# A change to a kernel

A Trainium2 kernel in raw Bass. Each change is traced through the code before it is run; then its result is given, and at the end why.

## The inputs

From the reference program:

~~~python
D_MODEL = 1024
BATCH = 1
SEQ = 256
DEPTH = 2
N_MIXERS = 2
N_ATTN_LAYERS = (DEPTH + 1) // 2
N_POOL_LAYERS = DEPTH // 2
N_HEADS = 16
QK_NOPE_DIM = 64
QK_ROPE_DIM = 32
V_HEAD_DIM = 64
Q_LORA_RANK = 256
KV_LORA_RANK = 128
ROPE_THETA = 10000.0
Q_BLOCK = 128
POOL_WINDOWS = (2, 4, 8, 16)
N_POOL_GROUPS = 4
POOL_GROUP_DIM = D_MODEL // N_POOL_GROUPS
N_EXPERT_GROUPS = 8
EXPERTS_PER_GROUP = 8
N_EXPERTS = N_EXPERT_GROUPS * EXPERTS_PER_GROUP
TOP_K_IN_GROUP = 2
D_EXPERT = 256
EXPERT_BLOCK = 128
DEEPNORM_ALPHA = (2 * DEPTH) ** 0.25
DEEPNORM_BETA = (8 * DEPTH) ** -0.25
LN_EPS = 1e-5
RMS_EPS = 1e-6
N_MEM = 256
EPS = 1e-6
NEG_INF = -1e30
DIFF_HEADS = 8
DIFF_QK_DIM = 64
DIFF_V_DIM = 2 * DIFF_QK_DIM
DIFF_QK_WIDTH = 2 * DIFF_HEADS * DIFF_QK_DIM
DIFF_WIDTH = DIFF_HEADS * DIFF_V_DIM
DIL_GROUPS = ((128, 1), (512, 4), (2048, 16))
N_DIL_GROUPS = len(DIL_GROUPS)
DIL_HEADS = 4
DIL_HEAD_DIM = 128
DIL_WIDTH = DIL_HEADS * DIL_HEAD_DIM
MEM_HEADS = 4
def setup_inputs(seed=0):
    out = dict(first_inputs(seed))
    for name, value in second_inputs(seed + 1).items():
        if name != "x":
            out[name + "_2"] = value
    return out
def setup_inputs(seed=0):
    import zlib
    import numpy as np
    out = dict(_drawn_inputs(seed))
    spreads = {}
    factors = {'mla_q_norm': 8.0,
     'mla_kv_norm': 8.0,
     'moe_b_grp': 8.0,
     'moe_b_exp': 8.0,
     'g_norm_2': 4.153,
     'diff_lambda_2': 2.995,
     'g_mem_2': 8.0,
     'g_final_2': 2.835}
    for name, (base, spread) in spreads.items():
        noise = np.random.default_rng([zlib.crc32(name.encode()), seed]).standard_normal(out[name].shape)
        drawn = base * np.exp(spread * noise) if base else spread * noise
        out[name] = __import__('jax').numpy.asarray(drawn.astype(out[name].dtype))
    for name, factor in factors.items():
        out[name] = (out[name] * factor).astype(out[name].dtype)
    return out
~~~

## The kernel

This version passes the check below. Parts that the changes do not touch are left out, as marked.

~~~python
from contextlib import ExitStack
import concourse.bass as bass
import numpy as np
from concourse import mybir
F32 = mybir.dt.float32
I32 = mybir.dt.int32
ALU = mybir.AluOpType
ACT = mybir.ActivationFunctionType
X = mybir.AxisListType.X
P = 128
T = 256
TT = T // P
D = 1024
KD = D // P
DEPTH = 2
ALPHA = (2 * DEPTH) ** 0.25
# ... lines 17 to 24 left out
NG, EG = 8, 8
NE = NG * EG
FE = 256
SL = 32
SWEEPS = T // SL
EB = P // SL
GROUPS = NE // EB
UPW = 2 * KD * FE
DNW = FE // P * D
UPS, DNS = 5, 8
RINGW = 24576
# ... lines 36 to 38 left out
LG, LH, HD = 3, 4, 128
DILATION = (1, 4, 16)
MH = 4
CW = 512
# ... lines 43 to 45 left out
GAPS = 2 * T
def bias_constants():
    rel = np.arange(GAPS) - (T - 1)
    half, exact = BUCKETS // 2, BUCKETS // 4
# ... lines 50 to 57 left out
        mask[DH + LH * g:DH + LH * (g + 1)] = np.where(seen, 0.0, NEG)
# ... lines 59 to 66 stand in the diff
             (("br_diff", 1), ("dil", 3), None), (w[18], None, None), (w[19], None, "dil")]
    plan += [(w[22], ("mem", 0), None), (w[23], ("mem", 1), None), (("br_dil", 0), ("mem", 2), None),
# ... lines 69 to 80 left out
TILES = dict(diff=KD, dil=LH, mem=MH, merged=KD)
LAM0 = [0.8 - 0.6 * float(np.exp(-0.3 * l)) for l in range(DEPTH)]
# ... lines 83 to 89 stand in the diff
            n += TURNS[job[0]]
        if after:
            at[after] = n
# ... lines 93 to 99 stand in the diff
    before = (p[:, None] < p[None, :]) * 1.0
# ... lines 101 to 119 left out
def build(nc, a, out):
    ctx = ExitStack()
    with ctx:
# ... lines 123 to 125 left out
        def sem(name):
            if name not in sems:
                sems[name] = ctx.enter_context(nc.semaphore(name))
            return sems[name]
        ps = ctx.enter_context(nc.psum_tensor("ps", [P, 8, 512], F32))
        ring = sb("ring", RINGW)
        x_tm = sb("x_tm", TT * D)[:, :].rearrange("p (t d) -> p t d", t=TT)
        xT = sb("xT", KD * T)[:, :].rearrange("p (k t) -> p k t", k=KD)
        consts = sb("consts", 3 * P + SL + 8 + SWEEPS + TT * T + RH)
        AW = 21888
        arena = sb("arena", AW)
# ... lines 137 to 144 left out
        ident, before, ones, place, falling, sweep_floor, causal, freq = views
        def carve(buf, start, *dims):
            n = int(np.prod(dims))
            v = buf[:, start:start + n]
            if len(dims) == 2:
                v = v.rearrange("p (a b) -> p a b", a=dims[0])
            if len(dims) == 3:
                v = v.rearrange("p (a b c) -> p a b c", a=dims[0], b=dims[1])
            return v
        def places(buf, start, end, *sizes):
            got, at = [], start
            for dims in sizes:
                got.append(carve(buf, at, *dims))
                at += int(np.prod(dims))
            assert at <= end, (at, end)
            return got
        def over(ap, axis, n):
            s = list(ap.shape)
            s.insert(axis, n)
            return ap.unsqueeze(axis).to_broadcast(s)
# ... lines 165 to 181 left out
        acc, Y, hA, sg, hT = places(arena, 0, 2 * TT * D, (TT, D), (D,), (EB, P), (EB, 2 * SL), (EB, 2 * SL))
        (Pm, CT, C, wr, br, lg, E1, E2, A, rank, Gt, tmp) = places(
            arena, 2 * TT * D + 2 * D, DN0, (2, TT * P), (TT * P,), (T,), (KD, NG + NE), (NG + NE,), (TT, NG + NE),
            (TT, NE), (TT, NE), (TT, NE), (TT, NE), (TT, NE), (TT, NE))
        xs = xT.rearrange("p k t -> p (k t)").rearrange("p (b k s) -> p b k s", b=2, k=KD)
        _tiny = [0]
        def tiny_at(*dims):
            v = carve(tiny, _tiny[0], *dims)
            _tiny[0] += int(np.prod(dims))
            assert _tiny[0] <= 640
            return v
# ... lines 193 to 196 left out
        cs = tiny_at(2, TT * RH)
        posf = tiny_at(TT)
# ... lines 199 to 205 stand in the diff
        nswf = tiny_at(4)
        stats = tiny_at(TT, 2 * 6)
# ... lines 208 to 210 left out
        pool_gain, pool_shift = places(gain_slot, 0, DNW, (D,), (D,))
        pool_y = carve(arena, 0, TT, D)
# ... lines 213 to 218 stand in the diff
        bias, mkT, mv = places(ring, tail, RINGW, (LG * LH, TT * T), (MH, T), (TT, MH * HD))
        ZB = KD * D + 0
        dqk, dv, dgt, lqk, lv, lgt, S3, PT3 = places(
            arena, 0, AW, (2 * KD, T), (TT, D), (TT, D), (2 * LG * LH, T), (TT, LG * LH * HD), (TT, LH * HD),
            (LG, TT * T), (LG, TT * T))
# ... lines 224 to 230 stand in the diff
        _tiny[0] = 0
        lam_in = carve(arena, 8192, DEPTH * 4, DQ)
# ... lines 233 to 235 left out
        ssq4 = tiny_at(4)
        ssq16 = tiny_at(DH, TT)
        nmx3, den3, rden3 = tiny_at(4), tiny_at(4), tiny_at(4)
        vare3, rt3, rt4 = tiny_at(16), tiny_at(16), tiny_at(16)
        assert _tiny[0] <= 320
# ... lines 241 to 246 stand in the diff
                self.eng, self.sem, self.n, self.base = eng, sem(name), 0, base
# ... lines 248 to 256 left out
        def chunk_source(l, chunk):
            name, c = chunk
# ... lines 259 to 266 stand in the diff
        def sp_second(sp):
            with sp.Fori(0, DEPTH) as l:
# ... lines 269 to 279 left out
        def pe_second(pe):
            with pe.Fori(0, DEPTH) as l:
                turned = [0]
                def turn_tiles(pairs):
                    n = turned[0]
                    for bank in pairs:
                        pe.wait_ge(sem("turn_taken"), l * NTURN + n + 1)
                        for c, src in enumerate(bank):
                            i = nc.tensor.transpose(ps[:, 5 + n % 2, c * P:(c + 1) * P], src, ident)
                        i.then_inc(sem("turn_full"), 1)
# ... lines 290 to 303 stand in the diff
                            tok = slice(t * P, (t + 1) * P)
# ... lines 305 to 325 left out
                    pe.wait_ge(sem("turn_read"), l * NTURN + turned[0])
# ... lines 327 to 341 left out
                def product(i, half):
# ... lines 343 to 345 left out
# ... lines 346 to 357 stand in the diff
                        t, cc = half // 2, half % 2
                        for k in range(KD // 2):
# ... lines 360 to 366 stand in the diff
                    m.then_inc(sem("bank_full"), 1)
                for i, (chunk, job, after) in enumerate(PLAN):
                    if job:
                        scores(*job, job_n)
                    if chunk[0] in ("br_diff", "br_dil", "br_mem", "w_out"):
                        what = dict(br_diff="diff", br_dil="dil", br_mem="mem", w_out="merged")[chunk[0]]
                        pe.wait_ge(sem("turn_read"), l * NTURN + TURN0[what] + TILES[what] // 2)
# ... lines 374 to 381 left out
                    if after:
                        pe.wait_ge(sem(f"{after}_ready2"), l + 1)
                        src = merged if after == "merged" else gate_of[after]
# ... lines 385 to 387 left out
        def by_feature(name, c):
# ... lines 389 to 404 stand in the diff
                    for dst in dsts:
                        act.wait_ge(sem("turn_full"), l * NTURN + n + 1)
                        src = ps[:, 5 + n % 2, :]
                        if len(dst.shape) == 3:
                            src = src.rearrange("p (a b) -> p a b", a=2)
                        nc.scalar.copy(dst, src).then_inc(sem("turn_read"), 1)
                        act.wait_ge(sem("turn_read"), l * NTURN + n + 1)
# ... lines 412 to 418 stand in the diff
# ... lines 419 to 432 left out
                def take(i, half):
# ... lines 434 to 437 left out
# ... lines 438 to 449 stand in the diff
                    elif 8 <= c < 14:
                        f = 4 * (c - 8) + 2 * half
                        nc.scalar.copy(lqk[:, f:f + 2, :], two).then_inc(taken, 1)
                    elif 14 <= c < 17:
                        nc.scalar.copy(lv[:, half, (c - 14) * CW:(c - 13) * CW], bank).then_inc(taken, 1)
                    elif c == 18:
                        nc.scalar.copy(mqT[:, 2 * half:2 * half + 2, :], two).then_inc(taken, 1)
# ... lines 457 to 485 left out
        def act_root2(act, k, n):
            act.wait_ge(sem("var_ready2"), k)
            nc.scalar.activation(rt3[:, 0:n], vare3[:, 0:n], ACT.Sqrt).then_inc(sem("root_ready2"), 1)
        def inverse_root2(v, ch, var, n, eps, k):
            ch(nc.vector.tensor_scalar(vare3[:, 0:n], var, eps, None, ALU.add))
            v.sem_inc(sem("var_ready2"), 1)
            v.wait_ge(sem("root_ready2"), k)
            ch(nc.vector.reciprocal(rt3[:, 0:n], rt3[:, 0:n]))
            ch(nc.vector.tensor_tensor(rt4[:, 0:n], rt3[:, 0:n], rt3[:, 0:n], ALU.mult))
            ch(nc.vector.tensor_tensor(rt4[:, 0:n], rt4[:, 0:n], vare3[:, 0:n], ALU.mult))
            ch(nc.vector.tensor_scalar(rt4[:, 0:n], rt4[:, 0:n], -0.5, 1.5, ALU.mult, ALU.add))
            ch(nc.vector.tensor_tensor(var, rt3[:, 0:n], rt4[:, 0:n], ALU.mult))
# ... lines 498 to 508 left out
        def dve_second(v):
            with v.Fori(0, DEPTH) as l:
# ... lines 511 to 522 stand in the diff
                v.sem_inc(sem("normed"), 1)
                job_n = 0
                def scale_max(kind, h, J):
                    if kind != "mem" and h == 0:
                        v.wait_ge(sem("bias_in"), (2 * l + (1 if kind == "diff" else 2)) * 32)
                    v.wait_ge(sem("s_full2"), l * NJOB + J + 1)
                    v.wait_ge(sem("turn_full"), l * NTURN + TURN0[(kind, h)])
# ... lines 530 to 630 left out
        def pool_second(pool):
            with pool.Fori(0, DEPTH) as l:
# ... lines 633 to 643 stand in the diff
                            pool.sem_inc(sem("loads_begun"), 1)
                        for t in range(TT):
                            src = bass.AP(gap_bias.tensor, h0 * P * GAPS + T - 1 - t * P, [[GAPS - 1, P], [P * GAPS, nh], [1, T]])
                            pool.dma_start(bias[:, 0:nh, t * T:(t + 1) * T], src).then_inc(sem("bias_in"), 16)
# ... lines 648 to 653 left out
        def load_up(sp, layer, e):
            w, got = up_slots[up_slot(layer, e)], sem(f"up_in{up_slot(layer, e)}")
            n1 = KD * FE
            sp.dma_start(w[:, 0:n1], a["moe_w1"][layer, e].rearrange("(p k) f -> p (k f)", k=KD)).then_inc(got, 16)
            sp.dma_start(w[:, n1:], a["moe_w3"][layer, e].rearrange("(p k) f -> p (k f)", k=KD)).then_inc(got, 16)
# ... lines 659 to 675 left out
                sp.wait_ge(sem("up"), i * NE + e - UPS + 1)
# ... lines 677 to 680 left out
        def load_again(sp, layer, i):
            for e in range(NE):
                sp.wait_ge(sem("up"), i * NE + (max(u for u in range(NE) if u % UPS == e % UPS) + 1 - NE
                                                        if e < UPS else e - UPS + 1))
                load_up(sp, layer, e)
                sp.wait_ge(sem("down"), i * (2 * GROUPS) + (
# ... lines 687 to 692 stand in the diff
# ... lines 693 to 696 left out
            sp.dma_start(pos_i[:, :], a["positions"][0].rearrange("(t p) -> p t", p=P),
# ... lines 698 to 708 stand in the diff
# ... lines 709 to 712 left out
# ... lines 713 to 722 stand in the diff
# ... lines 723 to 728 left out
            done = sp.value_load(nsw_i[0:1, 3:4], min_val=0, max_val=SWEEPS - 1)
# ... lines 730 to 751 stand in the diff
# ... lines 752 to 756 left out
            sp.wait_ge(sem("up"), (nsw + more) * NE)
            sp.sem_inc(sem("ring_free"), 1)
            sp_second(sp)
# ... lines 760 to 766 stand in the diff
                    i = nc.tensor.transpose(ps[:, bank, (k % 2) * T + t * P:(k % 2) * T + (t + 1) * P],
# ... lines 768 to 799 left out
                m.then_inc(sem("up"), 1)
# ... lines 801 to 854 left out
        def pe_route(pe, layer):
            pe.wait_ge(sem("xT_ready"), 4 * (layer + 2))
            pe.wait_ge(sem("route_in"), 64 * (layer + 1))
            for t in range(TT):
                for k in range(KD):
# ... lines 860 to 865 stand in the diff
                    nc.tensor.matmul(ps[:, 1, t * NE:(t + 1) * NE], ones, A[:, 0, :], start=True, stop=False)
# ... lines 867 to 872 left out
        def _(pe):
# ... lines 874 to 882 left out
            for t in range(TT):
                for k in range(KD):
# ... lines 885 to 890 stand in the diff
# ... lines 891 to 896 left out
# ... lines 897 to 903 stand in the diff
# ... lines 904 to 916 left out
                    pe.wait_ge(sem("k_ready"), c - 3)
# ... lines 918 to 924 left out
            for c in range(9):
                if c >= 4:
                    pe.wait_ge(sem("qT_ready"), c - 3)
                for u in range(2):
# ... lines 929 to 931 left out
                    for t in range(TT):
# ... lines 933 to 938 stand in the diff
# ... lines 939 to 981 left out
            for t in range(TT):
                for n in range(2):
                    for k in range(KD):
# ... lines 985 to 994 stand in the diff
# ... lines 995 to 1002 left out
# ... lines 1003 to 1008 stand in the diff
                            i = nc.tensor.matmul(ps[:, 2 * t + n, u * PG:(u + 1) * PG],
# ... lines 1010 to 1015 stand in the diff
# ... lines 1016 to 1019 left out
        def act_experts(act, layer):
            def take_x(i, g):
                if g >= 2:
                    act.wait_ge(sem("up"), i * NE + EB * (g - 1))
# ... lines 1024 to 1029 left out
                act.wait_ge(sem("up"), i * NE + EB * (g + 1))
# ... lines 1031 to 1045 left out
            def take_y(i, g):
                act.wait_ge(sem("down"), i * (2 * GROUPS) + 2 * g + 1)
                nc.scalar.copy(Y[:, 0:512], ps[:, 5, :]).then_inc(sem("y0_ready"), 1)
            first, end = sweeps(act, layer)
            with act.Fori(first, end) as i:
                act.wait_ge(sem("r_step"), i + 1 + layer)
                take_x(i, 0)
                for g in range(GROUPS):
                    take_up(i, g)
                    if g + 1 < GROUPS:
                        take_x(i, g + 1)
# ... lines 1057 to 1062 stand in the diff
        def act_xT(act, n):
            for c in range(4):
                act.wait_ge(sem("xT_ps"), 4 * n + c + 1)
# ... lines 1066 to 1087 stand in the diff
            nc.scalar.copy(cT[:, 0:2, :], ps[:, 2, :].rearrange("p (a b) -> p a b", a=2))
            nc.scalar.copy(cT[:, 2, :], ps[:, 3, 0:T]).then_inc(sem("cT_ready"), 1)
            for t in range(TT):
                for c in range(2):
                    act.wait_ge(sem("v_ps"), 2 * t + c + 1)
                    nc.scalar.copy(v_tm[:, t, c * 512:(c + 1) * 512], ps[:, 2 * t + c, :]).then_inc(sem("v_ready"), 1)
# ... lines 1094 to 1096 left out
                               ps[0:NOPE, c % 4, :].rearrange("p (a b) -> p a b", a=2)).then_inc(sem("k_ready"), 1)
# ... lines 1098 to 1100 left out
                               ps[0:QH, 4 + c % 4, :].rearrange("p (a b) -> p a b", a=2)).then_inc(sem("qT_ready"), 1)
            act.wait_ge(sem("qT_ps"), 9)
            nc.scalar.copy(kT[NOPE:QH, :, :], over(ps[NOPE:QH, 4, 0:T], 1, NH)).then_inc(sem("k_ready"), 1)
            act.sem_inc(sem("qT_ready"), 1)
# ... lines 1105 to 1113 left out
            def take_pT(h):
# ... lines 1115 to 1117 left out
                nc.scalar.copy(PT[:, h % 2, :], ps[:, 2 + h % 2, :]).then_inc(sem("pT_ready"), 1)
# ... lines 1119 to 1123 left out
            for c in range(4):
# ... lines 1125 to 1144 stand in the diff
            act.sem_inc(sem("bank_taken0"), 1)
            act.sem_inc(sem("bank_taken1"), 1)
            act_second(act)
            act.wait_ge(sem("x_ready2"), DEPTH + 1)
            for t in range(TT):
# ... lines 1150 to 1156 stand in the diff
        def inverse_root(v, ch, var, n, eps):
            ch(nc.vector.tensor_scalar(vare[:, 0:n], var, eps, None, ALU.add))
            v.sem_inc(sem("var_ready"), 1)
            roots[0] += 1
            v.wait_ge(sem("root_ready"), roots[0])
            ch(nc.vector.reciprocal(rt[:, 0:n], rt[:, 0:n]))
            ch(nc.vector.tensor_tensor(rt2[:, 0:n], rt[:, 0:n], rt[:, 0:n], ALU.mult))
            ch(nc.vector.tensor_tensor(rt2[:, 0:n], rt2[:, 0:n], vare[:, 0:n], ALU.mult))
            ch(nc.vector.tensor_scalar(rt2[:, 0:n], rt2[:, 0:n], -0.5, 1.5, ALU.mult, ALU.add))
            ch(nc.vector.tensor_tensor(var, rt[:, 0:n], rt2[:, 0:n], ALU.mult))
        def layer_norm(v, ch, n, f_of, g_, s_):
# ... lines 1168 to 1186 left out
            v.sem_inc(sem("ln_done"), 1)
        def first_max(ch, onehot, vals, mx, spare, spare1):
            ch(nc.vector.tensor_reduce(mx, vals, X, ALU.max))
            ch(nc.vector.tensor_tensor(spare, vals, over(mx, 2, 8), ALU.is_equal))
            ch(nc.vector.tensor_tensor(spare, spare, over(falling, 1, TT), ALU.mult))
            ch(nc.vector.tensor_reduce(spare1, spare, X, ALU.max))
            ch(nc.vector.tensor_tensor(onehot, spare, over(spare1, 2, 8), ALU.is_equal))
        def dve_route(v, ch, layer):
            v.wait_ge(sem("logits"), layer + 1)
# ... lines 1196 to 1203 stand in the diff
                                           lg[:, t, NG:].rearrange("p (g j) -> p g j", g=NG),
# ... lines 1205 to 1271 left out
            v.wait_ge(sem("acc_begun"), layer + 1)
# ... lines 1273 to 1287 left out
        def _(v):
# ... lines 1289 to 1298 left out
            for c in range(2):
# ... lines 1300 to 1304 left out
                ch(nc.vector.scalar_tensor_tensor(r_, k_, -PI_C, r_, ALU.mult, ALU.add))
# ... lines 1306 to 1311 stand in the diff
            ch(nc.vector.memset(qtm[:, :, NH, 0:NOPE], 0.0))
# ... lines 1313 to 1318 left out
            for c, (w, g, c0) in enumerate(((QL, qg, 0), (KVL, kvg, QL))):
                for t in range(TT):
# ... lines 1321 to 1326 stand in the diff
                    v.wait_ge(sem("q_ps"), m + 1)
# ... lines 1328 to 1355 left out
            def norm_o(h):
# ... lines 1357 to 1360 left out
                for t in range(TT):
# ... lines 1362 to 1367 stand in the diff
# ... lines 1368 to 1401 left out
# ... lines 1402 to 1412 stand in the diff
# ... lines 1413 to 1440 left out
~~~

## The check

Each version is built for the chip and then run in the instruction-level simulator with its race detector on. The run must end, and the outputs must be finite and agree with the reference within bounds. A version can fail by a data race, a semaphore race, a deadlock, NaN or inf, wrong values, a read of memory that it has not written, or a refusal by the build. The simulator fills memory that was never written with NaN and refuses most reads of bytes that still belong to an earlier tile.

## Change 1, to the kernel above

~~~diff
--- before.py
+++ after.py
@@ -59,8 +59,7 @@
     return np.concatenate([mask, onehot], 1).astype(np.float32)
 def layer_plan():
     w = [("w_in", c) for c in range(26)]
-    plan = [(("mem_kv", 0), None, None), (("mem_kv", 1), None, None)]
-    plan += [(w[c], None, None) for c in range(8)]
+    plan = [(w[c], None, None) for c in range(8)]
     plan += [(w[8 + h], ("diff", h), None) for h in range(8)]
     plan += [(w[16], None, None), (w[17], None, "diff")]
     plan += [(w[20], ("dil", 0), None), (("br_diff", 0), ("dil", 1), None), (w[21], ("dil", 2), None),
@@ -83,7 +82,7 @@
 def chunk_of(name, c=0):
     return [p[0] for p in PLAN].index((name, c))
 def turn_numbers():
-    at, n = {"mem_x": 0, "h": 4}, 8
+    at, n = {"h": 0}, 4
     for _, job, after in PLAN:
         if job:
             at[job] = n
@@ -93,7 +92,7 @@
             n += TILES[after] // 2
     return at, n
 TURN0, NTURN = turn_numbers()
-CHAINED = 193
+CHAINED = 191
 def shape_constants():
     p = np.arange(P)
     ident = np.eye(P)
@@ -199,7 +198,7 @@
         nmx = tiny_at(2, TT)
         den = tiny_at(2, TT)
         rden = tiny_at(2, TT)
-        gm, gx, gs, m1, m2, tx, rat, dn, g1, g2 = [tiny_at(TT) for _ in range(10)]
+        gmax, gx, gs, m1, m2, tx, rat, dn, g1, g2 = [tiny_at(TT) for _ in range(10)]
         geq, goh, es, eeq, o1, o2 = [tiny_at(TT, 8) for _ in range(6)]
         cmax = tiny_at(1)
         swf = tiny_at(SWEEPS)
@@ -213,6 +212,15 @@
         goh_e = tiny_at(TT, 8)
         vare, rt, rt2 = [tiny_at(4) for _ in range(3)]
         rope_tmp = carve(arena, 0, 4, (NH + 1) * RH)
+        gm = tiny_at(DEPTH, KD)
+        ssqm = tiny_at(TT)
+        mem_tm, memT = places(ring, 2 * UPW, 3 * UPW, (TT, D), (KD, T))
+        mem_sq = carve(arena, 8448, TT, D)
+        memT_of = [carve(ring, 2 * UPW, KD, T), carve(ring, 3 * UPW, KD, T)]
+        mk_w = [carve(ring, 0, KD, CW), carve(ring, UPW, KD, CW)]
+        mv_w = [carve(ring, UPW, KD, CW), carve(ring, 2 * UPW, KD, CW)]
+        mk_new = [carve(ring, s * UPW + KD * T, MH, T) for s in (2, 3)]
+        mv_new = [carve(ring, s * UPW + KD * T + MH * T, TT, MH * HD) for s in (2, 3)]
         cslots = [carve(ring, s * CHUNK, KD, CW) for s in range(CRINGS)]
         cslots_wide = [carve(ring, s * CHUNK, KD // 2, D) for s in range(CRINGS)]
         tail = CRINGS * CHUNK
@@ -224,7 +232,7 @@
         oaT, mqT, mgt = places(arena, 0, 4096, (KD, T), (MH, T), (TT, MH * HD))
         gates = carve(arena, 4096, TT, D)
         merged = dgt
-        h_tm, mem_tm, memT, g_x, g_m = places(arena, 8192, AW - 3072, (TT, D), (TT, D), (KD, T), (D,), (D,))
+        h_tm, g_x = places(arena, 8192, AW - 3072, (TT, D), (D,))
         obT, omT, mergedT = places(arena, 8192, 8192 + 6144, (LH, T), (MH, T), (KD, T))
         gate_of = dict(diff=dgt, dil=lgt, mem=mgt)
         turned_of = dict(diff=oaT, dil=obT, mem=omT, merged=mergedT)
@@ -241,6 +249,9 @@
         bias_mask, bias_onehot = S[:, 0, :], S[:, 1, :]
         rel_sb = PT[:, 0, 480:480 + BIASES]
         gap_bias = nc.dram_tensor("gap_bias", (BIASES, P, GAPS), F32).ap()
+        memT_dram = nc.dram_tensor("memT_dram", (P, KD * T), F32).ap()
+        mk_dram = nc.dram_tensor("mk_dram", (DEPTH, P, MH * T), F32).ap()
+        mv_dram = nc.dram_tensor("mv_dram", (DEPTH, P, TT * MH * HD), F32).ap()
         block = ctx.enter_context(nc.Block())
         class Chain:
             def __init__(self, eng, name, base=0):
@@ -259,8 +270,6 @@
             cols = slice(c * CW, (c + 1) * CW)
             if name == "w_in":
                 return a["w_in"][l, :, cols].rearrange("(p k) n -> p k n", k=KD)
-            if name == "mem_kv":
-                return a["w_mem_kv"][l, :, cols].rearrange("(p k) n -> p k n", k=KD)
             if name in ("br_diff", "w_out"):
                 return a[name if name == "w_out" else "w_" + name][l, :, cols].rearrange("(k p) n -> p k n", p=P)
             return a["w_" + name][l].rearrange("(k p) n -> p k n", p=P)
@@ -290,14 +299,15 @@
                         n += 1
                     turned[0] = n
                 pe.wait_ge(sem("normed"), l + 1)
-                for src in (mem_tm, h_tm):
-                    turn_tiles([[src[:, t, k::KD] for k in (2 * c, 2 * c + 1) for t in range(TT)] for c in range(4)])
-                pe.wait_ge(sem("turn_read"), l * NTURN + 8)
+                turn_tiles([[h_tm[:, t, k::KD] for k in (2 * c, 2 * c + 1) for t in range(TT)] for c in range(4)])
+                pe.wait_ge(sem("turn_read"), l * NTURN + 4)
                 job_n = 0
                 def scores(kind, h, J):
                     last = dict(diff=chunk_of("w_in", 3), dil=chunk_of("w_in", 17), mem=chunk_of("w_in", 19))[kind]
                     if h == 0:
                         wait_taken(pe, l, last)
+                        if kind == "mem":
+                            pe.wait_ge(sem("mkv_in"), l * 32 + 32)
                     pe.wait_ge(sem("s_taken2"), l * NJOB + J + 1)
                     for m in range(MAPS[kind]):
                         for t in range(TT):
@@ -346,12 +356,11 @@
                     pe.wait_ge(sem(f"bank_taken{n % 2}"), l * (NHALF // 2) + n // 2 + 1)
                     bank = ps[:, n % 2, :]
                     w = cslots[s]
-                    if name in ("w_in", "mem_kv") and ((name, c) == ("mem_kv", 0) or by_feature(name, c)):
-                        x_ = memT if name == "mem_kv" else xT
+                    if by_feature(name, c):
                         for u in range(2):
                             f = 2 * half + u
                             for k in range(KD):
-                                m = nc.tensor.matmul(bank[:, u * T:(u + 1) * T], w[:, k, f * P:(f + 1) * P], x_[:, k, :],
+                                m = nc.tensor.matmul(bank[:, u * T:(u + 1) * T], w[:, k, f * P:(f + 1) * P], xT[:, k, :],
                                                      start=(k == 0), stop=(k == KD - 1))
                     elif name in ("br_dil", "br_mem"):
                         x_, w = (obT if name == "br_dil" else omT), cslots_wide[s]
@@ -360,7 +369,7 @@
                             m = nc.tensor.matmul(bank, x_[:, k, t * P:(t + 1) * P], w[:, k, cc * CW:(cc + 1) * CW],
                                                  start=(k == 0), stop=(k == KD // 2 - 1))
                     else:
-                        x_ = dict(w_in=xT, mem_kv=memT, br_diff=oaT, w_out=mergedT)[name]
+                        x_ = dict(w_in=xT, br_diff=oaT, w_out=mergedT)[name]
                         for k in range(KD):
                             m = nc.tensor.matmul(bank, x_[:, k, half * P:(half + 1) * P], w[:, k, :],
                                                  start=(k == 0), stop=(k == KD - 1))
@@ -389,16 +398,14 @@
             return name == "w_in" and (c < 4 or 8 <= c < 14 or c == 18)
         def act_second(act):
             with act.Fori(0, DEPTH) as l:
-                act.wait_ge(sem("mem_in"), l * 16 + 16)
                 act.wait_ge(sem("x_ready2"), l + 1)
-                for n, src in enumerate((x_tm, mem_tm)):
-                    for t in range(TT):
-                        i = nc.scalar.activation(PT3.rearrange("p a b -> p (a b)")[:, 0:D], src[:, t, :], ACT.Square,
-                                                 accum_out=ssq4[:, 2 * n + t:2 * n + t + 1])
-                        i.then_inc(sem("ssq_each"), 1)
-                        act.wait_ge(sem("ssq_each"), l * 4 + 2 * n + t + 1)
+                for t in range(TT):
+                    i = nc.scalar.activation(PT3.rearrange("p a b -> p (a b)")[:, 0:D], x_tm[:, t, :], ACT.Square,
+                                             accum_out=ssq4[:, t:t + 1])
+                    i.then_inc(sem("ssq_each"), 1)
+                    act.wait_ge(sem("ssq_each"), l * TT + t + 1)
                 act.sem_inc(sem("ssq_ready2"), 1)
-                act_root2(act, l * 2 + 1, 4)
+                act_root2(act, l * 2 + 1, TT)
                 turned = [0]
                 def take_turned(dsts):
                     n = turned[0]
@@ -412,7 +419,6 @@
                         act.sem_inc(sem("turn_taken"), 1)
                         n += 1
                     turned[0] = n
-                take_turned([memT[:, 2 * c:2 * c + 2, :] for c in range(4)])
                 take_turned([xT[:, 2 * c:2 * c + 2, :] for c in range(4)])
                 job_n = 0
                 def exps(kind, h, J):
@@ -438,12 +444,7 @@
                     bank = ps[:, n % 2, :]
                     two = bank.rearrange("p (a b) -> p a b", a=2)
                     taken = sem(f"bank_taken{n % 2}")
-                    if name == "mem_kv":
-                        if c == 0:
-                            nc.scalar.copy(mkT[:, 2 * half:2 * half + 2, :], two).then_inc(taken, 1)
-                        else:
-                            nc.scalar.copy(mv[:, half, :], bank).then_inc(taken, 1)
-                    elif c < 4:
+                    if c < 4:
                         nc.scalar.copy(dqk[:, 4 * c + 2 * half:4 * c + 2 * half + 2, :], two).then_inc(taken, 1)
                     elif c < 6:
                         nc.scalar.copy(dv[:, half, (c - 4) * CW:(c - 3) * CW], bank).then_inc(taken, 1)
@@ -511,12 +512,9 @@
                 ch = Chain(v, "dve_chain2", l * CHAINED)
                 v.sem_inc(sem("x_ready2"), 1)
                 v.wait_ge(sem("ssq_ready2"), l + 1)
-                ch(nc.vector.tensor_scalar(ssq4, ssq4, 1.0 / D, None, ALU.mult))
-                inverse_root2(v, ch, ssq4, 4, 1e-6, l * 2 + 1)
-                v.wait_ge(sem("g_in"), (l + 1) * 32)
-                for t in range(TT):
-                    ch(nc.vector.scalar_tensor_tensor(mem_tm[:, t, :], mem_tm[:, t, :], ssq4[:, 2 + t:3 + t], g_m,
-                                                      ALU.mult, ALU.mult))
+                ch(nc.vector.tensor_scalar(ssq4[:, 0:TT], ssq4[:, 0:TT], 1.0 / D, None, ALU.mult))
+                inverse_root2(v, ch, ssq4[:, 0:TT], TT, 1e-6, l * 2 + 1)
+                v.wait_ge(sem("g_in"), (l + 1) * 16)
                 for t in range(TT):
                     ch(nc.vector.scalar_tensor_tensor(h_tm[:, t, :], x_tm[:, t, :], ssq4[:, t:t + 1], g_x, ALU.mult,
                                                       ALU.mult))
@@ -633,11 +631,12 @@
                 if True:
                     pool.wait_ge(sem("x_ready2"), l + 1)
                     pool.sem_inc(sem("loads_begun"), 1)
-                    pool.dma_start(mem_tm, a["mem"][0].rearrange("(t p) d -> p t d", p=P)).then_inc(sem("mem_in"), 16)
                     pool.dma_start(g_x, a["g_norm"][bass.ds(l, 1), :].rearrange("a d -> (a d)").partition_broadcast(P)
                                    ).then_inc(sem("g_in"), 16)
-                    pool.dma_start(g_m, a["g_mem"][bass.ds(l, 1), :].rearrange("a d -> (a d)").partition_broadcast(P)
-                                   ).then_inc(sem("g_in"), 16)
+                    pool.dma_start(mkT, mk_dram[bass.ds(l, 1)].rearrange("a p (h t) -> (a p) h t", h=MH)).then_inc(
+                        sem("mkv_in"), 16)
+                    pool.dma_start(mv, mv_dram[bass.ds(l, 1)].rearrange("a p (t n) -> (a p) t n", t=TT)).then_inc(
+                        sem("mkv_in"), 16)
                     for part, (h0, nh) in enumerate(((0, DH), (DH, LG * LH))):
                         if part:
                             pool.wait_ge(sem("max_ready2"), l * NJOB + DH)
@@ -687,6 +686,10 @@
                     2 * (max(u for u in range(NE) if u % DNS == e % DNS) // EB + 1 - GROUPS) if e < DNS
                     else 2 * ((e - DNS) // EB + 1)))
                 load_down(sp, layer, e)
+        def load_mem_w(sp, layer):
+            for c, w in enumerate((mk_w[layer], mv_w[layer])):
+                sp.dma_start(w, a["w_mem_kv"][layer, :, c * CW:(c + 1) * CW].rearrange("(p k) n -> p k n", k=KD)).then_inc(
+                    sem(f"mkv_w{c}"), 16)
         @block.sync
         def _(sp):
             sp.dma_start(x_tm, a["x"][0].rearrange("(t p) d -> p t d", p=P)).then_inc(sem("x_in"), 16)
@@ -698,11 +701,13 @@
                          allow_slow_non_contiguous=True).then_inc(sem("pos_in"), 16)
             sp.dma_start(qg, a["mla_q_norm"][0].partition_broadcast(P)).then_inc(sem("norm_in"), 16)
             sp.dma_start(kvg, a["mla_kv_norm"][0].partition_broadcast(P)).then_inc(sem("norm_in"), 16)
+            sp.dma_start(mem_tm, a["mem"][0].rearrange("(t p) d -> p t d", p=P)).then_inc(sem("mem_in"), 16)
+            sp.dma_start(gm, a["g_mem"].rearrange("l (p k) -> p l k", k=KD), allow_slow_non_contiguous=True).then_inc(
+                sem("gm_in"), 16)
             sp.dma_start(wuq, a["mla_w_uq"][0].rearrange("(k p) n -> p k n", p=P)).then_inc(sem("wuq_in"), 16)
             sp.dma_start(wukv, a["mla_w_ukv"][0]).then_inc(sem("wukv_in"), 16)
             sp.dma_start(wo, a["mla_w_o"][0].rearrange("(k p) n -> p k n", p=P)).then_inc(sem("wo_in"), 16)
-            for e in range(3):
-                load_up(sp, 0, e)
+            load_mem_w(sp, 0)
             sp.wait_ge(sem("q_ps"), 8)
             load_ln(sp, 0, 0, gain, shift)
             sp.wait_ge(sem("k_ps"), 8)
@@ -713,10 +718,17 @@
             sp.wait_ge(sem("f_ps"), 4)
             load_up(sp, 0, 3)
             load_up(sp, 0, 4)
+            sp.wait_ge(sem("mkv_ps"), 2)
+            load_up(sp, 0, 0)
             sp.wait_ge(sem("ln_done"), 1)
             load_ln(sp, 0, 1, gain, shift)
+            sp.wait_ge(sem("mkv_ps"), 4)
+            load_up(sp, 0, 1)
             sp.wait_ge(sem("A_ready"), 1)
             load_route(sp, 1)
+            sp.wait_ge(sem("mk_out"), 16)
+            sp.wait_ge(sem("mv_out"), 16)
+            load_up(sp, 0, 2)
             load_experts(sp, 0, 0)
             sp.wait_ge(sem("routed"), 1)
             nsw = sp.value_load(nsw_i[0:1, 0:1], min_val=1, max_val=SWEEPS)
@@ -730,22 +742,32 @@
             sp.wait_ge(sem("up"), done * NE + NE - 4)
             sp.dma_start(pband, a["band"]).then_inc(sem("pool_in"), 16)
             sp.dma_start(pw, a["pool_w"][0].rearrange("g (k p) n -> p g k n", p=P)).then_inc(sem("pool_in"), 16)
+            sp.wait_ge(sem("up"), done * NE + NE - 1)
+            load_mem_w(sp, 1)
+            sp.wait_ge(sem("up"), done * NE + NE)
+            sp.wait_ge(sem("memT_out"), 16)
+            sp.dma_start(memT_of[1], memT_dram.rearrange("p (k t) -> p k t", k=KD)).then_inc(sem("memT_in"), 16)
+            load_up(sp, 1, 0)
             sp.wait_ge(sem("down"), done * (2 * GROUPS) + 2 * GROUPS - 2)
             for dst_, src_ in ((pb, a["pool_b"]), (psc, a["pool_scale"])):
                 sp.dma_start(dst_, src_[0].partition_broadcast(P)).then_inc(sem("pool_in"), 16)
             load_ln(sp, 1, 0, pool_gain, pool_shift)
-            for e in range(4):
-                sp.wait_ge(sem("up"), done * NE + NE - 3 + e)
-                load_up(sp, 1, e)
             sp.wait_ge(sem("down"), nsw * (2 * GROUPS))
             for e in range(6):
                 load_down(sp, 1, e)
+            sp.wait_ge(sem("mkv_ps"), 6)
+            load_up(sp, 1, 1)
             sp.wait_ge(sem("ln_done"), 2)
             load_ln(sp, 1, 1, gain, shift)
             sp.wait_ge(sem("ln_done"), 3)
             load_up(sp, 1, 4)
             load_down(sp, 1, 6)
             load_down(sp, 1, 7)
+            sp.wait_ge(sem("mkv_ps"), 8)
+            load_up(sp, 1, 2)
+            sp.wait_ge(sem("mk_out"), 32)
+            sp.wait_ge(sem("mv_out"), 32)
+            load_up(sp, 1, 3)
             load_experts(sp, 1, nsw)
             sp.wait_ge(sem("routed"), 2)
             more = sp.value_load(nsw_i[0:1, 1:2], min_val=1, max_val=SWEEPS)
@@ -760,7 +782,27 @@
             sp.wait_ge(sem("final_ready"), 1)
             sp.dma_start(out[0].rearrange("(t p) d -> p t d", p=P), x_tm).then_inc(sem("out_done"), 16)
             sp.wait_ge(sem("out_done"), 16)
+        def mem_keys(pe, layer, half, bank):
+            if half == 0:
+                pe.wait_ge(sem(f"mkv_w0"), 16 * (layer + 1))
+            for u in range(2):
+                f = 2 * half + u
+                for k in range(KD):
+                    i = nc.tensor.matmul(ps[:, bank, u * T:(u + 1) * T], mk_w[layer][:, k, f * P:(f + 1) * P],
+                                         memT_of[layer][:, k, :], start=(k == 0), stop=(k == KD - 1))
+            i.then_inc(sem("mkv_ps"), 1)
+        def mem_values(pe, layer, half, bank):
+            if half == 0:
+                pe.wait_ge(sem(f"mkv_w1"), 16 * (layer + 1))
+            for k in range(KD):
+                i = nc.tensor.matmul(ps[:, bank, :], memT_of[layer][:, k, half * P:(half + 1) * P],
+                                     mv_w[layer][:, k, :], start=(k == 0), stop=(k == KD - 1))
+            i.then_inc(sem("mkv_ps"), 1)
         def transpose_x(pe, n):
+            if n == 1:
+                pe.wait_ge(sem("mkv_taken"), 3)
+            if n == 3:
+                pe.wait_ge(sem("mkv_taken"), 7)
             for k in range(KD):
                 bank = 4 + k // 2 % 4
                 for t in range(TT):
@@ -860,6 +902,7 @@
                     i = nc.tensor.matmul(ps[:, 0, t * 128:t * 128 + NG + NE], xT[:, k, t * P:(t + 1) * P], wr[:, k, :],
                                          start=(k == 0), stop=(k == KD - 1))
             i.then_inc(sem("logits"), 1)
+            mem_values(pe, layer, 1, 3)
             pe.wait_ge(sem("A_ready"), layer + 1)
             for t in range(TT):
                 if t:
@@ -885,6 +928,13 @@
                     i = nc.tensor.matmul(ps[:, t, 0:LAT], xT[:, k, t * P:(t + 1) * P], win[:, k, :],
                                          start=(k == 0), stop=(k == KD - 1))
             i.then_inc(sem("lat_ps"), 1)
+            pe.wait_ge(sem("mem_normed"), 1)
+            for c in range(4):
+                for u in range(2):
+                    for t in range(TT):
+                        i = nc.tensor.transpose(ps[:, 4 + c, u * T + t * P:u * T + (t + 1) * P],
+                                                mem_tm[:, t, 2 * c + u::KD], ident)
+                i.then_inc(sem("memT_ps"), 1)
             pe.wait_ge(sem("lat_normed"), 1)
             for c in range(3):
                 for t in range(TT):
@@ -897,7 +947,9 @@
             m = 0
             for t in range(TT):
                 for c in range(4):
-                    if m >= 4:
+                    if m < 4:
+                        pe.wait_ge(sem("memT_taken"), m + 1)
+                    else:
                         pe.wait_ge(sem("q_ready"), m - 3)
                     for k in range(2):
                         i = nc.tensor.matmul(ps[:, 4 + m % 4, 0:4 * QH], cT[:, k, t * P:(t + 1) * P],
@@ -933,6 +985,9 @@
                         i = nc.tensor.transpose(ps[0:QH, 4 + c % 4, u * T + t * P:u * T + (t + 1) * P],
                                                 qtm[:, t, h, :], ident)
                 i.then_inc(sem("qT_ps"), 1)
+            pe.wait_ge(sem("qT_ready"), 7)
+            pe.wait_ge(sem("memT0_ready"), 1)
+            mem_keys(pe, 0, 0, 6)
             pe.wait_ge(sem("k_ready"), 9)
             pe.wait_ge(sem("qT_ready"), 9)
             def scores(h):
@@ -985,10 +1040,16 @@
                         i = nc.tensor.matmul(ps[:, 2 * t + n, :], o_T[:, k, t * P:(t + 1) * P],
                                              wo[:, k, n * 512:(n + 1) * 512], start=(k == 0), stop=(k == KD - 1))
                     i.then_inc(sem("f_ps"), 1)
+            pe.wait_ge(sem("mkv_taken"), 1)
+            mem_keys(pe, 0, 1, 6)
+            mem_values(pe, 0, 0, 7)
             pe.wait_ge(sem("ln_done"), 1)
             transpose_x(pe, 1)
             pe_route(pe, 0)
             pe_experts(pe, 0)
+            pe.wait_ge(sem("memT_in"), 16)
+            for half in range(2):
+                mem_keys(pe, 1, half, half)
             pw, pband, pb, psc = pool_places
             pe.wait_ge(sem("ln_done"), 2)
             pe.wait_ge(sem("pool_in"), 64)
@@ -1003,6 +1064,8 @@
             for t in range(TT):
                 for n in range(2):
                     pe.wait_ge(sem("pool_ready"), 2 * n + 2)
+                    if t == 0:
+                        pe.wait_ge(sem("mkv_taken"), 6)
                     for u in range(2):
                         g = 2 * n + u
                         for k in range(2):
@@ -1010,6 +1073,8 @@
                                                  xT[:, 2 * g + k, t * P:(t + 1) * P], pw[:, 2 * g + k, :],
                                                  start=(k == 0), stop=(k == 1))
                     i.then_inc(sem("f_ps"), 1)
+            pe.wait_ge(sem("pool_ready"), 4)
+            mem_values(pe, 1, 0, 7)
             pe.wait_ge(sem("ln_done"), 3)
             transpose_x(pe, 3)
             pe_route(pe, 1)
@@ -1057,6 +1122,13 @@
                     silu(i, g)
                     take_weights(i, g)
                     take_y(i, g)
+        def take_mem(act, layer, n, bank):
+            act.wait_ge(sem("mkv_ps"), 4 * layer + n + 1)
+            if n < 2:
+                nc.scalar.copy(mk_new[layer][:, 2 * n:2 * n + 2, :],
+                               ps[:, bank, :].rearrange("p (a b) -> p a b", a=2)).then_inc(sem("mkv_taken"), 1)
+            else:
+                nc.scalar.copy(mv_new[layer][:, n - 2, :], ps[:, bank, :]).then_inc(sem("mkv_taken"), 1)
         def act_root(act, k, n):
             act.wait_ge(sem("var_ready"), k)
             nc.scalar.activation(rt[:, 0:n], vare[:, 0:n], ACT.Sqrt).then_inc(sem("root_ready"), 1)
@@ -1066,22 +1138,28 @@
                 nc.scalar.copy(xT[:, 2 * c:2 * c + 2, :], ps[:, 4 + c, :].rearrange("p (a b) -> p a b", a=2)).then_inc(
                     sem("xT_ready"), 1)
         def act_route(act, layer):
+            act.wait_ge(sem("ln_done"), 2 * layer + 1)
+            nc.scalar.mul(acc, x_tm, ALPHA).then_inc(sem("acc_begun"), 1)
             act.wait_ge(sem("g_centred"), layer + 1)
             nc.scalar.activation(goh_e, geq, ACT.Exp).then_inc(sem("g_exp"), 1)
+            take_mem(act, layer, 3, 3)
             act.wait_ge(sem("e_gap"), layer + 1)
             nc.scalar.activation(rat, tx, ACT.Exp).then_inc(sem("e_exp"), 1)
-            act.wait_ge(sem("ln_done"), 2 * layer + 1)
-            nc.scalar.mul(acc, x_tm, ALPHA).then_inc(sem("acc_begun"), 1)
         @block.scalar
         def _(act):
             act_xT(act, 0)
+            act.wait_ge(sem("mem_in"), 16)
+            for t in range(TT):
+                i = nc.scalar.activation(mem_sq[:, t, :], mem_tm[:, t, :], ACT.Square, accum_out=ssqm[:, t:t + 1])
+            i.then_inc(sem("ssq_mem"), 1)
+            act_root(act, 1, TT)
             act.wait_ge(sem("lat_sb"), 1)
             for t in range(TT):
                 nc.scalar.activation(PT[:, t, 0:QL], lat[:, t, 0:QL], ACT.Square, accum_out=ssq[:, t, 0:1])
                 i = nc.scalar.activation(PT[:, t, QL:QL + KVL], lat[:, t, QL:QL + KVL], ACT.Square,
                                          accum_out=ssq[:, t, 1:2])
             i.then_inc(sem("ssq"), 1)
-            act_root(act, 1, 4)
+            act_root(act, 2, 4)
             act.wait_ge(sem("angles"), 1)
             nc.scalar.activation(cs, rr, ACT.Sin).then_inc(sem("cs"), 1)
             act.wait_ge(sem("cT_ps"), 1)
@@ -1125,20 +1203,25 @@
                 act.wait_ge(sem("oT_ps"), c + 1)
                 nc.scalar.copy(o_T[:, 2 * c:2 * c + 2, :], ps[:, c, :].rearrange("p (a b) -> p a b", a=2)).then_inc(
                     sem("oT_ready"), 1)
-            act_root(act, 2, TT)
+            act_root(act, 3, TT)
+            take_mem(act, 0, 1, 6)
+            take_mem(act, 0, 2, 7)
             act_xT(act, 1)
             act_route(act, 0)
             act_experts(act, 0)
-            act_root(act, 3, TT)
+            act_root(act, 4, TT)
+            for n in range(2):
+                take_mem(act, 1, n, n)
             for c in range(4):
                 act.wait_ge(sem("pool_ps"), c + 1)
                 nc.scalar.copy(xT[:, 2 * c:2 * c + 2, :], ps[:, 4 + c, :].rearrange("p (a b) -> p a b", a=2)).then_inc(
                     sem("pool_ready"), 1)
-            act_root(act, 4, TT)
+            take_mem(act, 1, 2, 7)
+            act_root(act, 5, TT)
             act_xT(act, 2)
             act_route(act, 1)
             act_experts(act, 1)
-            act_root(act, 5, TT)
+            act_root(act, 6, TT)
             act.wait_ge(sem("lam_dots"), 1)
             nc.scalar.activation(lam_exp, lam_dot, ACT.Exp).then_inc(sem("lam_exps"), 1)
             act.sem_inc(sem("turn_taken"), 2)
@@ -1150,7 +1233,7 @@
                 i = nc.scalar.activation(PT3.rearrange("p a b -> p (a b)")[:, 0:D], x_tm[:, t, :], ACT.Square,
                                          accum_out=ssq4[:, t:t + 1])
                 i.then_inc(sem("ssq_each"), 1)
-                act.wait_ge(sem("ssq_each"), 4 * DEPTH + t + 1)
+                act.wait_ge(sem("ssq_each"), TT * DEPTH + t + 1)
             act.sem_inc(sem("ssq_ready2"), 1)
             act_root2(act, 2 * DEPTH + 1, TT)
         roots = [0]
@@ -1196,8 +1279,8 @@
             v.wait_ge(sem("route_in"), 64 * (layer + 1))
             for t in range(TT):
                 ch(nc.vector.tensor_tensor(lg[:, t, :], ps[:, 0, t * 128:t * 128 + NG + NE], br, ALU.add))
-            first_max(ch, goh, lg[:, :, 0:NG], gm, geq, gx)
-            ch(nc.vector.tensor_tensor(geq, lg[:, :, 0:NG], over(gm, 2, 8), ALU.subtract))
+            first_max(ch, goh, lg[:, :, 0:NG], gmax, geq, gx)
+            ch(nc.vector.tensor_tensor(geq, lg[:, :, 0:NG], over(gmax, 2, 8), ALU.subtract))
             v.sem_inc(sem("g_centred"), 1)
             for t in range(TT):
                 ch(nc.vector.tensor_tensor(tmp[:, t, 0:NE].rearrange("p (g j) -> p g j", g=NG),
@@ -1306,6 +1389,12 @@
                 ch(nc.vector.tensor_scalar(r_, r_, float(c * np.pi / 2), 3.1415925, ALU.add, ALU.min))
                 ch(nc.vector.tensor_scalar(r_, r_, -3.1415925, None, ALU.max))
             v.sem_inc(sem("angles"), 1)
+            v.wait_ge(sem("ssq_mem"), 1)
+            ch(nc.vector.tensor_scalar(ssqm, ssqm, 1.0 / D, None, ALU.mult))
+            inverse_root(v, ch, ssqm, TT, 1e-6)
+            for t in range(TT):
+                ch(nc.vector.tensor_scalar(mem_tm[:, t, :], mem_tm[:, t, :], ssqm[:, t:t + 1], None, ALU.mult))
+            v.sem_inc(sem("mem_normed"), 1)
             v.wait_ge(sem("lat_ps"), 1)
             ch(nc.vector.tensor_copy(lat, ps[:, 0:2, 0:LAT]))
             v.sem_inc(sem("lat_sb"), 1)
@@ -1321,6 +1410,10 @@
                     part = lat[:, t, c0:c0 + w]
                     ch(nc.vector.scalar_tensor_tensor(part, part, ssq[:, t, c:c + 1], g, ALU.mult, ALU.mult))
             v.sem_inc(sem("lat_normed"), 1)
+            for c in range(4):
+                v.wait_ge(sem("memT_ps"), c + 1)
+                nc.vector.tensor_copy(memT[:, 2 * c:2 * c + 2, :],
+                                      ps[:, 4 + c, :].rearrange("p (a b) -> p a b", a=2)).then_inc(sem("memT_taken"), 1)
             m = 0
             for t in range(TT):
                 for c in range(4):
@@ -1362,6 +1455,10 @@
                     i = nc.vector.tensor_scalar(o_tm[:, t, h * VD:(h + 1) * VD], ps[:, 4 + h % 2, t * VD:(t + 1) * VD],
                                                 rden[:, h % 2, t:t + 1], None, ALU.mult)
                 i.then_inc(sem("o_ready"), 1)
+            v.wait_ge(sem("memT_out"), 16)
+            v.wait_ge(sem("mkv_ps"), 1)
+            nc.vector.tensor_copy(mk_new[0][:, 0:2, :], ps[:, 6, :].rearrange("p (a b) -> p a b", a=2)).then_inc(
+                sem("mkv_taken"), 1)
             v.wait_ge(sem("gap_out"), 16)
             mask(0)
             for h in range(NH + 1):
@@ -1402,11 +1499,27 @@
         def _(pool):
             pool.wait_ge(sem("gap_ready"), 1)
             pool.dma_start(gap_bias, over(bias_mask[0:BIASES, :], 1, P)).then_inc(sem("gap_out"), 16)
+            pool.wait_ge(sem("gm_in"), 16)
+            pool.wait_ge(sem("memT_taken"), 4)
+            nc.gpsimd.tensor_tensor(memT_of[0], memT, over(gm[:, 0, :], 2, T), ALU.mult).then_inc(sem("memT0_ready"), 1)
+            pool.wait_ge(sem("memT0_ready"), 1)
+            nc.gpsimd.tensor_tensor(memT, memT, over(gm[:, 1, :], 2, T), ALU.mult).then_inc(sem("memT1_ready"), 1)
+            pool.wait_ge(sem("memT1_ready"), 1)
+            pool.dma_start(memT_dram.rearrange("p (k t) -> p k t", k=KD), memT).then_inc(sem("memT_out"), 16)
+            for layer in range(DEPTH):
+                pool.wait_ge(sem("mkv_taken"), 4 * layer + 2)
+                pool.dma_start(mk_dram[layer].rearrange("p (h t) -> p h t", h=MH), mk_new[layer]).then_inc(
+                    sem("mk_out"), 16)
+                pool.wait_ge(sem("mkv_taken"), 4 * layer + 4)
+                pool.dma_start(mv_dram[layer].rearrange("p (t n) -> p t n", t=TT), mv_new[layer]).then_inc(
+                    sem("mv_out"), 16)
             pool.wait_ge(sem("ln_done"), 4)
             pool.dma_start(lam_in.rearrange("p a b -> p (a b)"),
                            a["diff_lambda"].rearrange("l a d -> (l a d)").partition_broadcast(P)).then_inc(
                 sem("lam_in"), 16)
             pool.wait_ge(sem("gap_out"), 16)
+            pool.wait_ge(sem("mk_out"), 16 * DEPTH)
+            pool.wait_ge(sem("mv_out"), 16 * DEPTH)
             pool_second(pool)
             pool.wait_ge(sem("x_ready2"), DEPTH + 1)
             pool.dma_start(g_x, a["g_final"].partition_broadcast(P)).then_inc(sem("gf_in"), 16)
~~~

### Trace

1. Inventory, in diff order.
- `layer_plan`, `turn_numbers`, `CHAINED`: two chunks and four turns leave; 193 becomes 191.
- `gm` becomes `gmax`; new `gm`, `ssqm`, and ring views `mem_tm`, `memT`, `memT_of`, `mk_w`, `mv_w`, `mk_new`, `mv_new`; `mem_sq` in the arena; `g_x` moves; three DRAM tensors.
- Second phase: `mem_kv` goes from the SP source, PE and ACT, and the `mem_tm` products from DVE; Pool loads `mkT`, `mv` from DRAM with `mkv_in`.
- SP: `load_mem_w`, reordered `load_up`. PE: `mem_keys`, `mem_values`, memory transposes. ACT: memory squares, `take_mem`, roots renumbered, the `acc` copy moved. DVE: memory norm, `memT` copies, one `mk_new` copy. Pool: gain products and stores.

2. Ring addresses. `UPW` = 2·8·256 = 4096. `mem_tm` is 8192–10240 and `memT` 10240–12288, exactly slot 2. `memT_of[0]` is 8192–10240, over `mem_tm`; `mk_new[0]` is 10240–11264 and `mv_new[0]` 11264–12288, over `memT`. Layer 1: `mk_w` slot 1, `mv_w` slot 2, `memT_of[1]` 12288–14336, `mk_new[1]` and `mv_new[1]` 14336–16384 in slot 3. The old code loaded slots 0–2 at the start without a wait, so they begin free.

3. Is `mem_tm` overwritten too early? Pool writes `memT_of[0]` after `memT_taken` 4; those DVE copies follow `memT_ps`, hence PE's reads; ACT's reads precede `ssq_mem`. Is `memT` overwritten under its DMA? DVE waits `memT_out` 16 before `mk_new[0][:, 0:2]`; ACT's halves need `mkv_ps` 2, and PE waits `mkv_taken` 1 before issuing that product. Both overlays are ordered. Pool also waits `memT0_ready` and `memT1_ready` between its own steps.

4. Gain layout. `gm` takes `"l (p k) -> p l k"`: partition p, column k is feature 8p+k. `mem_tm[:, t, 2*c+u::KD]` transposed puts 8p+k on partition p; the weights use `"(p k) n"`. They agree. The GpSimd operands are SBUF, legal.

5. First PE use. Transposes fill banks 4–7 after `mem_normed`; q products for m=0..3 wait `memT_taken` m+1, later m wait `q_ready`. Could DVE and PE cross? DVE raises `mem_normed` before `lat_ps`; PE raises `lat_ps` first and needs `mem_normed` next. No cycle. Roots: memory 1, latent 2, norms 3, 4, 5, 6, matching DVE's running `roots[0]`.

6. Layer 0 products. `mem_keys(0,0,6)` waits `qT_ready` 7; c=6 is the last in bank 6 (c=8 uses bank 4). DVE takes it, `mkv_taken`=1. Half 1 reuses bank 6 after that wait; values half 0 use bank 7, last used by c=7 and covered by `qT_ready` 9. `transpose_x(1)` waits `mkv_taken` 3. Values half 1 use bank 3 after `ln_done` 1, which follows the norm that read `f`. Counts for `mkv_taken`: DVE 1, ACT 2, 3, 4; Pool stores at 2 and 4. No increment can arrive out of that order, since each PE product follows the earlier takes or ACT takes in sequence.

7. Deadlock around `gap_ready`: Pool waits it before the memory products, PE waits `memT0_ready`. The producer of `gap_ready` is left out; DVE's `gap_out` wait before `mask(0)` stood there already, and no printed line makes it depend on attention. No cycle is visible. In `act_route`, `take_mem(layer, 3, 3)` waits a product PE issues right after `logits`, before `A_ready`; `g_exp` is already given. It ends.

8. SP reloads. Slot 0 after `mkv_ps` 2 (keys done); slot 1 after 4 (values done); slot 2 after both stores reach 16. Layer 1: the old waits put expert 60 in slot 0 and 63 in slot 3. `load_mem_w(1)` waits `up` at NE−1, so experts 61 and 62 have left slots 1 and 2; `memT_of[1]` waits NE, so 63 has left slot 3. Reloads wait `mkv_ps` 6, 8, and stores at 32. The waits on SP always name work that PE reaches without the slot being awaited: `pe_route(1)` needs `route_in`, loaded before.

9. Layer 1 PSUM. `mem_keys(1, half, half)` writes banks 0 and 1 straight after `pe_experts`, with `memT_in` and `mkv_w0` as its waits, whose loads SP issues after waits for `up` and, for `memT_in`, `memT_out`. Does another engine still read banks 0 or 1 from the last expert group? The printed reader, `take_y`, uses bank 5; the other experts' banks and closing waits are left out, so this stays open. Afterwards the pool products wait `mkv_taken` 6 before banks 0 and 1; values half 0 use bank 7 after `pool_ready` 4; `transpose_x(3)` waits 7; bank 3 follows `ln_done` 3. The Trainium skill's PSUM page says two engines in one bank and quadrant collide, so bank order is what matters here.

10. Moved `acc` copy: it waits `ln_done` 2·layer+1; `pool_y` over the same arena start is consumed by the norm before `ln_done` 3. ACT reaches `e_exp` after `take_mem`, so bank 3 is read before DVE obtains `e_exp`.

11. Second phase. `g_x` falls at 10240–11264, over `lqk` and `mergedT`. Pool loads it after `x_ready2`, raised by DVE after the layer; the old `mem_tm` DMA landed at 10240 under the same wait. `lqk` is written at chunk 8, after `normed`. `mkT` and `mv` are loaded after `x_ready2` and read after `mkv_in` l·32+32; `mv` is read later on PE. `g_in` is one DMA, (l+1)·16. `ssq_each` runs l·TT, final TT·DEPTH. `CHAINED` loses the two `mem_tm` products: 191. Turns: PE 4, ACT 4, numbering from 4; parity of the bank unchanged since four left. The plan drops from 34 to 32 chunks, an even change for the two banks.

12. Pool waits both stores at 16·DEPTH before `pool_second`, so the DRAM reads are ordered. `mem_sq` at arena 8448–10496 is scratch; its neighbours at that hour are left out.

13. Weighing: no certain fault appears on the printed lines. The riskiest new access is the keys product into banks 0 and 1 after the experts; a data race there is the main alternative. The riskiest overlay, `mk_new[0]` over `memT`, is closed by `v.wait_ge(sem("memT_out"), 16)`. The forecast is that it passes.

Verdict before the run: it passes the check (chance of passing: 66 in 100).

### Result

The version failed with a semaphore race.

~~~text
SemaphoreRace: PE (I-2330) waits for semaphore $171 qT_ready >= 7, which can be met by Activation (I-10807) (incremented it to 6), Activation (I-10809) (incremented it to 7) and also by Activation (I-10807) (incremented it to 6), Activation (I-10814) (incremented it to 9): on hardware the wait may pass after either.
~~~

## Why change 1 failed

Another version passed the same check. Against the failing version:

~~~diff
--- before.py
+++ after.py
@@ -985,9 +985,9 @@
                         i = nc.tensor.transpose(ps[0:QH, 4 + c % 4, u * T + t * P:u * T + (t + 1) * P],
                                                 qtm[:, t, h, :], ident)
                 i.then_inc(sem("qT_ps"), 1)
-            pe.wait_ge(sem("qT_ready"), 7)
+            pe.wait_ge(sem("k_ready"), 8)
             pe.wait_ge(sem("memT0_ready"), 1)
-            mem_keys(pe, 0, 0, 6)
+            mem_keys(pe, 0, 0, 3)
             pe.wait_ge(sem("k_ready"), 9)
             pe.wait_ge(sem("qT_ready"), 9)
             def scores(h):
@@ -1457,7 +1457,7 @@
                 i.then_inc(sem("o_ready"), 1)
             v.wait_ge(sem("memT_out"), 16)
             v.wait_ge(sem("mkv_ps"), 1)
-            nc.vector.tensor_copy(mk_new[0][:, 0:2, :], ps[:, 6, :].rearrange("p (a b) -> p a b", a=2)).then_inc(
+            nc.vector.tensor_copy(mk_new[0][:, 0:2, :], ps[:, 3, :].rearrange("p (a b) -> p a b", a=2)).then_inc(
                 sem("mkv_taken"), 1)
             v.wait_ge(sem("gap_out"), 16)
             mask(0)
~~~

The rule, from the message, is that a wait must be met by one set of increments. The PSUM skill page says why a bare increment can overtake a copy: a sequencer-only increment waits for dispatch of earlier engine work, not its completion.

ACT's copies for c = 0..7 raise `qT_ready` to 8, each with its own `.then_inc`. After `act.wait_ge(sem("qT_ps"), 9)` come the `kT` copy and `act.sem_inc(sem("qT_ready"), 1)`, attached to no copy. PE raises `qT_ps` to 9 needing only `qT_ready` 5. So after the sixth copy the bare increment can supply the seventh count, with the copy of c=6 still reading bank 6. `pe.wait_ge(sem("qT_ready"), 7)` then passes. I-10809 is likely that copy and I-10814 the bare increment, which the run placed at 9.

The passing kernel's waits are safe: those up to 5 come before `qT_ps` can reach 9, and 9 needs every increment.

Hunk 1 is a cure: `k_ready` is raised by completed copies on ACT, a strict FIFO, so 8 means the c=7 copy has left bank 3. Hunk 2 moves the DVE read to that bank.

A chip could be harmed: PE would write bank 6 under ACT's read, a collision by the PSUM page (not run).

The trace in hindsight. Step 6 went wrong. It said "`mem_keys(0,0,6)` waits `qT_ready` 7; c=6 is the last in bank 6" and took the count 7 as proof that the seventh copy had finished. It listed no incrementers of `qT_ready`, though it did so for `mkv_taken`. The bare `act.sem_inc(sem("qT_ready"), 1)` is printed, as is `pe.wait_ge(sem("qT_ready"), c - 3)`, whose largest value is 5; together they show that the ninth increment may already be out when PE reaches the new wait.

Step 11's totals of 34 and 32 chunks cannot be counted from the printed plan; only the loss of two is shown, and that is what the parity needs. The final step's main alternative, banks 0 and 1 after the experts, was not the failure: `mem_keys(pe, 1, half, half)` is untouched by the repair and passed the check.

To carry over. When a change adds a wait at an intermediate count of an existing semaphore, list every increment that may have fired by then; a bare `sem_inc` after engine copies can stand in for an unfinished copy.
